# A change to a kernel

A Trainium2 kernel in Tile. Each change is traced through the code before it is run; then its result is given, and at the end why.

## The inputs

From the reference program:

~~~python
D_MODEL = 1024
BATCH = 1
SEQ = 256
DEPTH = 2
GRID_W = 64
CTX_LEN = 256
N_MIXERS = 3
N_POOL_LAYERS = len(range(0, DEPTH, N_MIXERS))
N_DIFF_LAYERS = len(range(1, DEPTH, N_MIXERS))
N_NAT_LAYERS = len(range(2, DEPTH, N_MIXERS))
D_FF = ((8 * D_MODEL // 3 + 255) // 256) * 256
N_MOD = 9
POOL_WINDOWS = (2, 4, 8, 16)
POOL_GROUPS = len(POOL_WINDOWS)
POOL_GW = D_MODEL // POOL_GROUPS
DIFF_HEADS = 8
DIFF_HD = D_MODEL // DIFF_HEADS // 2
NAT_HEADS = 16
NAT_HD = D_MODEL // NAT_HEADS
NAT_WIN_ROWS = 8
NAT_WIN_COLS = 16
ROPE_THETA = 10000.0
Q_BLOCK = 128
NORM_EPS = 1e-6
HEAD_DIM = 64
N_A_LAYERS = DEPTH // 2
N_B_LAYERS = DEPTH - N_A_LAYERS
MEM_LEN = 256
MEM_HEADS = 4
MEM_W = MEM_HEADS * HEAD_DIM
RWKV_HEADS = (D_MODEL - MEM_W) // HEAD_DIM
RWKV_W = RWKV_HEADS * HEAD_DIM
DECAY_LORA = 64
AAA_LORA = 64
GATE_LORA = 128
RWKV_SHIFT_W = 3 * RWKV_W + DECAY_LORA + AAA_LORA + GATE_LORA
A_IN_W = RWKV_SHIFT_W + MEM_W
DIL_GROUP_HEADS = 4
BLOCK = 128
def setup_inputs(seed=0):
    out = dict(first_inputs(seed))
    for name, value in second_inputs(seed + 1).items():
        if name != "x":
            out[name + "_2"] = value
    return out
def setup_inputs(seed=0):
    import zlib
    import numpy as np
    out = dict(_drawn_inputs(seed))
    spreads = {}
    factors = {'ffn_pre_norm_2': 4.526,
     'mix_norm_2': 3.098,
     'ffn_post_norm_2': 5.571,
     'mem_norm_2': 8.0,
     'mem_q_norm_2': 8.0,
     'mem_k_norm_2': 8.0,
     'a_w_up_2': 4.593,
     'a_a0_2': 3.288,
     'a_kk_scale_2': 51.008,
     'a_k_a_2': 5.88,
     'a_lnx_g_2': 26.386,
     'a_lnx_b_2': 53.551,
     'b_q_norm_2': 8.0,
     'kv_norm_2': 8.0,
     'kv_k_norm_2': 8.0,
     'rel_bias_2': 12.093}
    for name, (base, spread) in spreads.items():
        noise = np.random.default_rng([zlib.crc32(name.encode()), seed]).standard_normal(out[name].shape)
        drawn = base * np.exp(spread * noise) if base else spread * noise
        out[name] = __import__('jax').numpy.asarray(drawn.astype(out[name].dtype))
    for name, factor in factors.items():
        out[name] = (out[name] * factor).astype(out[name].dtype)
    return out
~~~

## The kernel

This version passes the check below. Parts that the changes do not touch are left out, as marked.

~~~python
import math
from contextlib import ExitStack
import concourse.bass as bass
import concourse.tile as tile
from concourse import mybir
from concourse._compat import with_exitstack
F32 = mybir.dt.float32
F32R = mybir.dt.float32r
I32 = mybir.dt.int32
U8 = mybir.dt.uint8
AF = mybir.ActivationFunctionType
ALU = mybir.AluOpType
AX = mybir.AxisListType
PSUM = bass.MemoryType.PSUM
DRAM = bass.MemoryType.DRAM
D = 1024
NC = 8
T = 256
FF = 2816
HALF = 11
EPS = 1e-6
LNX_EPS = 64e-5
LAM_INIT = 0.8 - 0.6 * math.exp(-0.3)
CONSTS = {1: [("perm", 128), ("cos", 256), ("sin", 256)],
          2: [("blk", 128), ("blk2", 2), ("smask", 256), ("gmask", 128), ("xmask", 128), ("eye", 64), ("hsel", 128)]}
NCONST = {i: sum(w for _, w in c) for i, c in CONSTS.items()}
MAGIC = 0x5F3759DF
class Core:
    def __init__(self, ctx, tc, a):
        self.tc, self.nc, self.a = tc, tc.nc, a
        self.ctx, self.scopes, self.pages, self.banks = ctx, [None] * 3, {}, {}
        self.beside = None
        self.cst = self.pool("cst", 1)
        self.res = self.pool("res", 1)
        self.smp = self.pool("smp", 2)
        self.drp = self.pool("drp", 1, space=DRAM)
        self.rawp, self.whp, self.wlp = self.pool("rawp", 2), self.pool("whp", 3), self.pool("wlp", 3)
        nc = self.nc
        self.ones = self.cst.tile([128, 128], F32, name="ones")
        nc.vector.memset(self.ones, 1.0)
        self.magic = self.cst.tile([128, 1], I32, name="magic")
        nc.vector.memset(self.magic, MAGIC)
    def pool(self, name, bufs, ctx=None, **k):
        return (ctx or self.ctx).enter_context(self.tc.tile_pool(name=name, bufs=bufs, **k))
    def stage(self, name, banks, level=2, **bufs):
        for n in range(2, level - 1, -1):
            if self.scopes[n] is not None:
                self.scopes[n].close()
                self.scopes[n] = None
        sc = self.scopes[level] = ExitStack()
        self.pages.update({r: self.pool(r + name, b, sc) for r, b in bufs.items()})
        self.banks.update({r: (self.pool("m" + r + name, b, sc, space=PSUM), r) for r, b in banks.items()})
    def close(self):
        for n in range(2, -1, -1):
            if self.scopes[n] is not None:
                self.scopes[n].close()
# ... lines 57 to 69 left out
    def load_first(self):
        nc = self.nc
        self.vecs = self.cst.tile([128, NV], F32, name="vecs")
        nc.sync.dma_start(out=self.vecs, in_=self.a["vecs"])
        self.ident = self.cst.tile([128, 128], F32, name="ident")
        nc.sync.dma_start(out=self.ident, in_=self.a["ident"])
    def side(self, **bufs):
        if self.beside is not None:
            self.beside.close()
        self.beside = ExitStack()
        self.pages.update({r: self.pool(r + "side", b, self.beside, side="right") for r, b in bufs.items()})
    def page(self, dt=F32, name="pg", n=512, role=None):
        role = role or ("g" if n > 272 else "hp")
        return self.pages[role].tile([128, n], dt, tag=role, name=name)
    def bank(self, name, role="s", n=512):
        pool, tag = self.banks[role]
        return pool.tile([128, n], F32, tag=tag, name=name)
    def mm(self, name):
        return self.bank(name, "m")
    def ms(self, name):
        return self.bank(name, "s")
    def sm(self, shape, name="sm", tag=None):
        return self.smp.tile(shape, F32, tag=tag or name, name=name)
    def wblk(self, src, n):
        nc = self.nc
        raw = self.rawp.tile([128, 2048], F32, tag="raw", name="raw")
        nc.sync.dma_start(out=raw[:, :n], in_=src)
        hi = self.whp.tile([128, 2048], F32R, tag="hi", name="whi")
        lo = self.wlp.tile([128, 2048], F32R, tag="lo", name="wlo")
        h = n // 2
        for s in (slice(0, h), slice(h, n)):
            nc.scalar.copy(out=hi[:, s], in_=raw[:, s])
            nc.vector.tensor_sub(lo[:, s], raw[:, s], hi[:, s].bitcast(F32))
        return hi, lo
    def mac3(self, out, wh, wl, xh, xl, start, stop):
        mmul = self.nc.tensor.matmul
        mmul(out, lhsT=wh, rhs=xh, start=start, stop=False)
        mmul(out, lhsT=wh, rhs=xl, start=False, stop=False)
        mmul(out, lhsT=wl, rhs=xh, start=False, stop=stop)
    def split(self, hi, lo, x):
        self.nc.scalar.copy(out=hi, in_=x)
        self.nc.vector.tensor_sub(lo, x, hi.bitcast(F32))
    def scaled_split(self, hi, lo, x, col):
        self.nc.scalar.mul(out=hi, in_=x, mul=col)
        self.nc.vector.scalar_tensor_tensor(out=lo, in0=x, scalar=col, in1=hi.bitcast(F32), op0=ALU.mult, op1=ALU.subtract)
    def rsqrt(self, out, v, n, tag="rs", times=1.0):
        nc = self.nc
        y = self.sm([128, n], tag + "_y")
        u = self.sm([128, n], tag + "_u")
        p = self.sm([128, n], tag + "_p")
        vi, yi = v.bitcast(I32), y.bitcast(I32)
        stt, tt = nc.vector.scalar_tensor_tensor, nc.vector.tensor_tensor
        nc.vector.tensor_scalar(out=yi, in0=vi, scalar1=1, scalar2=None, op0=ALU.logical_shift_right)
        nc.vector.tensor_sub(yi, self.magic.to_broadcast([128, n]), yi)
        tt(out=u, in0=y, in1=y, op=ALU.mult)
        tt(out=u, in0=u, in1=v, op=ALU.mult)
        stt(out=p, in0=u, scalar=-10 / 3, in1=u, op0=ALU.add, op1=ALU.mult)
        stt(out=y, in0=p, scalar=5.0, in1=y, op0=ALU.add, op1=ALU.mult)
        stt(out=u, in0=y, scalar=-27 / 1024 * times, in1=y, op0=ALU.mult, op1=ALU.mult)
        tt(out=u, in0=u, in1=v, op=ALU.mult)
        stt(out=out, in0=u, scalar=9 / 16 * times, in1=y, op0=ALU.add, op1=ALU.mult)
    def squares(self, x, scale=None, more=0.0):
        nc = self.nc
        acc = self.page(name="acc", n=256, role="st")
        for k in range(NC):
            q = self.page(name="sq", n=256, role="st") if k else acc
            nc.scalar.activation(out=q, in_=x[k], func=AF.Square, scale=scale(k) if scale else 1.0)
            if k == 1 and more:
                nc.vector.scalar_tensor_tensor(out=acc, in0=acc, scalar=more, in1=q, op0=ALU.add, op1=ALU.add)
            elif k:
                nc.vector.tensor_add(acc, acc, q)
        return acc
    def token_sums(self, ps, acc):
        for t in range(2):
            self.nc.tensor.matmul(ps[:, t:t + 1], lhsT=acc[:, t * 128:(t + 1) * 128], rhs=self.ones[:, 0:1], start=True, stop=True)
    def spread(self, r):
        nc = self.nc
        dg = self.page(name="dg", n=256, role="st")
        for t in range(2):
            nc.vector.tensor_scalar(out=dg[:, t * 128:(t + 1) * 128], in0=self.ident, scalar1=r[:, t:t + 1], scalar2=None, op0=ALU.mult)
        pb = self.ms("rbp")
        nc.tensor.matmul(pb[:, 0:T], lhsT=self.ones, rhs=dg, start=True, stop=True)
        rb = self.page(name="rb", n=256, role="st")
        nc.scalar.copy(out=rb, in_=pb[:, 0:T])
        return rb
    def stats(self, x, bc=True):
        nc = self.nc
        acc = self.squares(x, more=EPS * D / 128)
        ps = self.ms("ssp")
        self.token_sums(ps, acc)
        r = self.sm([128, 2], "st_r")
        self.rsqrt(r, ps[:, 0:2], 2, times=math.sqrt(D))
        return r, self.spread(r) if bc else None
    def norm_twice(self, s):
        nc = self.nc
        g = self.sm([128, NC], "fpg")
        nc.vector.tensor_tensor(out=g, in0=self.vec("final_g", 0, NC), in1=self.vec("ffn_pre_norm", 0, NC), op=ALU.mult)
        x = self.gained(s, lambda k: g[:, k:k + 1])
        acc = [self.squares(s), self.squares(s, lambda k: self.vec("final_g", k))]
        ps = self.ms("ssp")
        for i in range(2):
# ... lines 171 to 182 left out
        rb = self.spread(r)
        for k in range(NC):
            nc.vector.scalar_tensor_tensor(out=s[k], in0=s[k], scalar=self.vec("final_g", k), in1=rb, op0=ALU.mult, op1=ALU.mult)
        return x, rb2
    def modulate(self, s, i, rb, A, B, xh, xl, sl=None):
        nc = self.nc
        sl = sl or slice(i * T, i * T + T)
        for k in range(NC):
            h = self.page(name="h", n=256)
            nc.vector.scalar_tensor_tensor(out=h, in0=s[k][i], scalar=A(k), in1=rb, op0=ALU.mult, op1=ALU.mult)
            nc.scalar.activation(out=xh[k][:, sl], in_=h, func=AF.Identity, bias=B(k))
            nc.vector.scalar_tensor_tensor(out=xl[k][:, sl], in0=h, scalar=B(k), in1=xh[k][:, sl].bitcast(F32), op0=ALU.add, op1=ALU.subtract)
    def swiglu_in(self, w, j, k0, xh, xl, gh, gl, sl):
        nc = self.nc
        n = sl.stop - sl.start
        wh, wl = w
        pg, pu = self.mm("pg_"), self.bank("pu_", "f")
        for g, ps in ((0, pg), (1, pu)):
# ... lines 201 to 203 left out
        sg = self.page(name="sg", n=n)
        nc.scalar.activation(out=sg[:, :n], in_=pg[:, :n], func=AF.Silu)
        nc.vector.tensor_tensor(out=sg[:, :n], in0=sg[:, :n], in1=pu[:, :n], op=ALU.mult)
        nc.scalar.copy(out=gh[:, sl], in_=sg[:, :n])
# ... lines 208 to 212 left out
        def take(n):
            for _ in range(min(n, len(fill))):
                fill.pop(0)()
        parts = [slice(0, T), slice(T, 2 * T)]
        for half in range(2):
            g = {}
            def w1(j):
                g[j] = self.page(F32R, "gh"), self.page(F32R, "gl")
                return self.wblk(w_in[half * HALF + j], 2048)
# ... lines 222 to 239 left out
            def p2(d, w, sl):
                n = sl.stop - sl.start
                ps = self.mm("py")
                for k in range(HALF):
                    c = slice(k * 128, k * 128 + 128)
                    self.mac3(ps[:, :n], w[0][:, c], w[1][:, c], g[k][0][:, sl], g[k][1][:, sl], k == 0, k == HALF - 1)
                for i, q in enumerate(parts):
                    if q.start >= sl.start and q.stop <= sl.stop:
                        o = slice(q.start - sl.start, q.stop - sl.start)
                        nc.vector.scalar_tensor_tensor(out=s[d][i], in0=ps[:, o], scalar=gate(d, i), in1=s[d][i], op0=ALU.mult, op1=ALU.add)
# ... lines 250 to 261 left out
    def ada_setup(self):
        nc = self.nc
        cc = self.sm([128, NC, 2], "cc")
        nc.sync.dma_start(out=cc, in_=self.a["cc"])
        self.sc = self.own.tile([128, NC, 32], F32, name="sc")
        nc.vector.memset(self.sc, 0.0)
        nc.scalar.activation(out=self.sc[:, :, 0:2], in_=cc, func=AF.Silu)
        self.pick = self.own.tile([128, 2, 32], F32, name="pick")
        nc.vector.memset(self.pick, 0.0)
        for i in range(2):
            nc.vector.memset(self.pick[:, i, i:i + 1], 1.0)
        self.mod = [self.own.tile([128, 72, 2], F32, name=f"mod{l}") for l in range(2)]
    def ada_product(self, ps, c, x, start, stop):
        n = x.shape[1] // 4
        for j in range(4):
            xj = x.rearrange("p (u j c) -> p j u c", j=4, c=256)[:, j]
            self.nc.tensor.matmul(ps[32 * j:32 * j + 32, :n], lhsT=c, rhs=xj, start=start, stop=stop, tile_position=(0, 32 * j))
    def ada_cols(self, l, m, ps, units=1):
        nc = self.nc
        row = self.page(name="adr")
        nc.scalar.copy(out=row[:, :units * T], in_=ps[:, :units * T])
# ... lines 283 to 291 left out
    def ada_start(self):
        pools = [(self.rawp, "raw"), (self.whp, "hi"), (self.wlp, "lo")]
        ps = self.bank("adp", "ad")
        for k in range(NC):
            pool, tag = pools[k % 3]
            raw = pool.tile([128, 2048], F32, tag=tag, name="araw")
            self.nc.sync.dma_start(out=raw, in_=self.a["ada_w"][0, k * 128:(k + 1) * 128, 0:2048])
            self.ada_product(ps, self.sc[:, k, :], raw, k == 0, k == NC - 1)
            if k == NC - 1:
                self.ada_cols(0, 0, ps, 2)
            yield
    def ada_steps(self, l, m, direct=False):
        nc = self.nc
        box = {}
# ... lines 306 to 328 left out
    def vec(self, name, i=0, n=1):
        o = VEC[name] + i
        return self.vecs[:, o:o + n]
    def mcol(self, l, m):
        t = self.mod[l]
        return lambda k, i: t[:, m * 8 + k, i:i + 1]
    def scale_cols(self, l, n, m, name):
        t = self.own.tile([128, NC, 2], F32, name=name)
        g = self.vec("norm_g", (l * 3 + n) * 8, 8).rearrange("p (k o) -> p k o", o=1)
        self.nc.vector.scalar_tensor_tensor(out=t, in0=self.mod[l][:, m * 8:m * 8 + 8, :], scalar=1.0,
                                            in1=g.to_broadcast([128, NC, 2]), op0=ALU.add, op1=ALU.mult)
        return lambda k, i: t[:, k, i:i + 1]
    def gate_cols(self, l, m, name):
        t = self.own.tile([128, NC, 2], F32, name=name)
        self.nc.vector.tensor_scalar(out=t, in0=self.mod[l][:, m * 8:m * 8 + 8, :], scalar1=0.5, scalar2=None, op0=ALU.mult)
        return lambda k, i: t[:, k, i:i + 1]
# ... lines 345 to 359 left out
    def pool_tokens(self, s, i, z, coef):
        nc = self.nc
        for d in range(NC):
            ps = self.bank("pps", "f")
            bd = self.band[d // 2]
            for t, c in ((0, slice(0, T)), (1, slice(96, T))):
                nc.tensor.matmul(ps[:, c], lhsT=z[t, d // 4][:, (d % 4) * 128:(d % 4) * 128 + 128], rhs=bd[:, t * T + c.start:t * T + T], start=t == 0, stop=t == 1)
            nc.vector.scalar_tensor_tensor(out=s[d][i], in0=ps[:, :T], scalar=coef(d, i), in1=s[d][i], op0=ALU.mult, op1=ALU.add)
    def diff_attention(self, s, xh, xl, norm1, wqkv, wo, gate):
        nc = self.nc
        LI = LAM_INIT
# ... lines 371 to 378 left out
        nlam = self.own.tile([128, 1], F32, name="nlam")
        nc.vector.tensor_sub(nlam, le[:, 1:2], le[:, 0:1])
        nc.vector.tensor_scalar(out=nlam, in0=nlam, scalar1=-LI, scalar2=None, op0=ALU.add)
        subg = self.own.tile([128, 1], F32, name="subg")
        nc.vector.tensor_scalar(out=subg, in0=self.vec("diff_subln_g"), scalar1=1.0 - LI, scalar2=None, op0=ALU.mult)
        def rope(out, ps):
            x = self.page(name="rx", n=256, role="qt")
            nc.scalar.copy(out=x, in_=ps)
            pr = self.mm("prot")
            nc.tensor.matmul(pr[:, :T], lhsT=self.perm, rhs=x, start=True, stop=True)
            t = self.page(name="rt", n=256, role="qt")
            nc.vector.tensor_tensor(out=t, in0=pr[:, :T], in1=self.sin, op=ALU.mult)
            nc.vector.tensor_tensor(out=x, in0=x, in1=self.cos, op=ALU.mult)
            nc.vector.tensor_add(out, x, t)
        def fm(ps, w, e, sl):
            for k in range(NC):
                c = slice(k * 256 + e * 128, k * 256 + e * 128 + 128)
                self.mac3(ps, w[0][:, c], w[1][:, c], xh[k][:, sl], xl[k][:, sl], k == 0, k == NC - 1)
        def tm(ps, w, t):
            for k in range(NC):
                c = slice(k * 256, k * 256 + 256)
                sl = slice(t * 128, t * 128 + 128)
                self.mac3(ps, xh[k][:, sl], xl[k][:, sl], w[0][:, c], w[1][:, c], k == 0, k == NC - 1)
# ... lines 402 to 498 left out
    def first_block(self, s, loads):
        nc, a = self.nc, self.a
        def run(steps):
            for f in steps:
                f()
        w_in = lambda l, n: a["ffn_w_in"][l * 2 + n]
        w_out = lambda l, n: a["ffn_w_out"][l * 2 + n]
        st = {}
# ... lines 507 to 520 left out
        def parts(l, n, m):
            A, B = self.scale_cols(l, n, m + 1, f"A{l}{n}"), self.mcol(l, m)
            x = [[self.page(F32R, "x" + p, role="x") for _ in range(NC)] for p in "hl"]
            return (lambda i: self.modulate(s, i, st[i][1], lambda k: A(k, i), lambda k: B(k, i), *x), *x)
        def mixed(i):
            A, B = self.scale_cols(0, 1, 4, f"A01{i}"), self.mcol(0, 3)
            p = [self.page(F32R, "ph", role="x") for _ in range(NC)]
            self.modulate(s, i, st[i][1], lambda k: A(k, i), lambda k: B(k, i), [t[:, 0:T] for t in p], [t[:, T:2 * T] for t in p], slice(0, T))
            return p
        box = {}
        def post(*l):
            def f(i):
                st[i] = self.stats([t[i] for t in s])
                if i == 0:
                    box["x"] = parts(*l) if l else mixed(0)
                    if l:
                        box["x"][0](0)
            return f
        for l in range(2):
# ... lines 540 to 545 left out
            if l == 0:
# ... lines 547 to 550 left out
                co = self.own.tile([128, NC, 2], F32, name="pco")
# ... lines 552 to 560 left out
            else:
# ... lines 562 to 566 left out
                A, B = self.scale_cols(1, 2, 7, "A12"), self.mcol(1, 6)
# ... lines 568 to 573 left out
    def gained(self, s, gain, role="x", shift=None):
        out = []
        for k in range(NC):
            n = T + 2 if shift else T
            p = self.page(F32R, "xg", 2 * n, role=role)
            hi, lo = p[:, 0:n], p[:, n:2 * n]
            if shift:
                self.split(hi[:, T:n], lo[:, T:n], shift(k).to_broadcast([128, 2]))
            self.scaled_split(hi[:, 0:T], lo[:, 0:T], s[k], gain(k))
            out.append((hi, lo))
        return out
    def fm(self, ps, w, e, x, n=NC, wc=256):
        for k in range(n):
            c = slice(k * wc + e * 128, k * wc + e * 128 + 128)
            self.mac3(ps, w[0][:, c], w[1][:, c], *x[k], k == 0, k == n - 1)
    def tm(self, ps, w, t, x):
        for k in range(NC):
            c = slice(k * 256, k * 256 + 256)
            xt = [q[:, t * 128:t * 128 + 128] for q in x[k]]
            self.mac3(ps, *xt, w[0][:, c], w[1][:, c], k == 0, k == NC - 1)
    def ffn_one(self, s, x, rb, w_in, w_out, gate=None, parts=1, mid=None):
        nc = self.nc
        n = x[0][0].shape[1]
# ... lines 597 to 660 left out
    def query(self, ps, gain, ss, i, role, tmp=None):
        nc = self.nc
        q = self.page(name="qz", n=256, role=role)
        nc.scalar.mul(out=q, in_=ps, mul=gain)
        sq = self.page(name="qs", n=256, role=tmp)
        nc.scalar.square(out=sq, in_=ps)
        for t in range(2):
            nc.tensor.matmul(ss[:, t, 2 * i:2 * i + 2], lhsT=sq[:, t * 128:t * 128 + 128], rhs=self.blk2, start=True, stop=True)
        return q
# ... lines 670 to 686 left out
    def rwkv_mix(self, s, kv):
        nc, a = self.nc, self.a
        x = self.gained(s, lambda k: self.vec("mix_norm", k))
        r, rb = self.stats(s)
        lora = [self.page(name="lora", role="lora") for _ in range(3)]
        for i in range(3):
            nc.gpsimd.dma_start(out=lora[i], in_=a["lora"][:, i * 512:i * 512 + 512])
        up = lambda c: lora[c // 4][:, (c % 4) * 128:(c % 4) * 128 + 128]
        wa0 = self.sm([128, 12], "wa0")
        nc.vector.tensor_scalar(out=wa0, in0=self.vec("a_w0", 0, 12), scalar1=0.5, scalar2=None, op0=ALU.mult)
        mu1 = self.sm([128, 20], "mu1")
        nc.vector.tensor_scalar(out=mu1, in0=self.vec("a_shift_mu", 0, 20), scalar1=-1.0, scalar2=1.0, op0=ALU.mult, op1=ALU.add)
        w_in = a["a_w_in"]
        own = lambda name, n: self.pages["bd"].tile([128, n], F32, tag=name, name=name)
        bd = [own(f"bd{t}", 512) for t in "abk"]
        ar = [own(f"ar{z}", 768) for z in range(3)]
        for t in bd:
            nc.gpsimd.memset(t, 0.0)
        for t in ar:
            nc.gpsimd.tensor_copy(t.rearrange("p (n j) -> p n j", n=4)[:, :, 128:192],
                                  self.eye.rearrange("p (o i) -> p o i", o=1).to_broadcast([128, 4, 64]))
        lead = ["m", "l", "l", "cw", "cy", "m", "l", "l"]
        def project(c, wb):
            ps = self.bank("prw", lead.pop(0) if lead else "m")
            self.fm(ps[:, :T], wb, c % 2, x)
            return ps[:, 0:T]
        def shifted(c, wb):
            ps = project(c, wb)
            p = self.page(name="pr", n=256)
            nc.vector.tensor_tensor(out=p, in0=ps, in1=rb, op=ALU.mult)
            o = self.page(name="pj", n=256, role="pj")
            nc.scalar.mul(out=o, in_=p, mul=mu1[:, c:c + 1])
            nc.vector.scalar_tensor_tensor(out=o[:, 1:T], in0=p[:, 0:T - 1], scalar=self.vec("a_shift_mu", c), in1=o[:, 1:T], op0=ALU.mult, op1=ALU.add)
            return o
        wb = self.wblk(w_in[9], 2048)
        wa, gl = shifted(18, wb), shifted(19, wb)
        wz = self.page(name="wz", role="wz")
        nc.gpsimd.memset(wz, 0.0)
        nc.scalar.activation(out=wz[0:64, 0:T], in_=wa[0:64, :], func=AF.Tanh)
        nc.scalar.copy(out=wz[64:128, T:2 * T], in_=wa[64:128, :])
        nc.scalar.activation(out=gl, in_=gl, func=AF.Tanh, scale=0.5)
        nc.vector.tensor_scalar(out=gl, in0=gl, scalar1=1.0, scalar2=0.5, op0=ALU.add, op1=ALU.mult)
        raw, y = {}, {}
        ws = {}
        def load(c):
            if c % 2 == 0:
                ws[c // 2] = [self.wblk(w_in[n + c // 2], 2048) for n in (3, 0, 6)]
            raw[c] = [shifted(n + c, w) for n, w in zip((6, 0, 12), ws[c // 2])]
        def pair(c):
            return self.rwkv_pair(c, *raw[c], wz, gl, wa0, up, bd, ar[c % 3], y)
        ys = {}
        def part(i):
            p = self.page(F32R, "ym", role="x")
            ys[i] = p[:, 0:T], p[:, T:2 * T]
            return ys[i]
        def memory():
            wq = self.wblk(w_in[10], 2048)
            gain = self.query_gain("mem_q_norm", "mem_k_norm", 0)
            ssq = self.ms("ssq")
            sq3 = ssq[:, 0:8].rearrange("p (t n) -> p t n", t=2)
            qz = [self.query(project(20 + e, wq), gain, sq3, e, "pj") for e in range(2)]
            sc = self.query_scale(sq3, r, 4, "mq")
            for p in range(2):
                self.mem_pair(p, qz[p], sc[:, :, 2 * p:2 * p + 2], kv, part(6 + p), "g", "s", "m", ("x", "x", "hp"))
# ... lines 751 to 773 left out
    def rwkv_pair(self, c, k0, r0, v0, wa, gl, wa0, up, bd, ar, y):
        nc = self.nc
        mm = nc.tensor.matmul
        H = [slice(0, 64), slice(64, 128)]
        E0 = math.exp(-0.5)
        v4 = lambda t: t.rearrange("p (n i) -> p n i", n=4)
        tmp = lambda name, n=256, role="tm": self.page(name=name, n=n, role=role)
        hp = lambda name, role: v4(tmp(name, 256, role))
        wide = lambda name, role: v4(tmp(name, 512, role))
        bc = lambda m, w=64: m.rearrange("p (o i) -> p o i", o=1).to_broadcast([128, 4, w])
        sel = lambda t: (lambda h, n: t[h, n, :])
        tt = nc.vector.tensor_tensor
        stt = nc.vector.scalar_tensor_tensor
        bdA, bdB, bdK = (v4(t) for t in bd)
        ar = v4(ar)
        sg = self.page(name="sgm", role="sg")
        pz = self.ms("pz")
        mm(pz, lhsT=up(c), rhs=wa, start=True, stop=True)
        for i in range(2):
            nc.scalar.activation(out=sg[:, i * T:i * T + T], in_=pz[:, i * T:i * T + T], func=AF.Tanh, scale=0.5, bias=wa0[:, 6 * i + c:6 * i + c + 1])
        nc.vector.tensor_scalar(out=sg, in0=sg, scalar1=1.0, scalar2=0.5, op0=ALU.add, op1=ALU.mult)
        cs, aa = sg[:, 0:T], sg[:, T:2 * T]
        nc.vector.tensor_tensor_scan(cs, self.smask, cs, 0.0, ALU.mult, ALU.add)
        kk = tmp("kk")
# ... lines 798 to 809 left out
        nc.scalar.copy(out=rt[0:2, :], in_=kn[0:2, 0:T])
        P = tmp("P", 260).rearrange("p (n i) -> p n i", n=4)
# ... lines 812 to 816 left out
        nc.vector.tensor_copy(pc, P[:, :, 64])
        mm(kn[:, T:2 * T], lhsT=self.hsel[0:2, :], rhs=rt[0:2, :], start=True, stop=True)
        tt(out=kk, in0=kk, in1=kn[:, T:2 * T], op=ALU.mult)
        al, rh = ar[:, :, 0:64], ar[:, :, 64:128]
        stt(out=al, in0=v4(kk), scalar=-1.0, in1=P[:, :, 0:64], op0=ALU.mult, op1=ALU.mult)
        for i, h in enumerate(H):
            nc.scalar.copy(out=bdA[h, :, 64 * i:64 * i + 64], in_=al[h])
        nc.gpsimd.tensor_tensor(out=rh, in0=v4(r0), in1=P[:, :, 1:65], op=ALU.mult)
        tt(out=kk, in0=kk, in1=aa, op=ALU.mult)
        for i, h in enumerate(H):
            tt(out=bdB[h, :, 64 * i:64 * i + 64], in0=v4(kk)[h], in1=pinv[h], op=ALU.mult)
        nc.vector.tensor_scalar(out=aa, in0=aa, scalar1=-1.0, scalar2=self.vec("a_k_a", c), op0=ALU.add, op1=ALU.mult)
        stt(out=k0, in0=aa, scalar=1.0, in1=k0, op0=ALU.add, op1=ALU.mult)
        for i, h in enumerate(H):
            tt(out=bdK[h, :, 64 * i:64 * i + 64], in0=v4(k0)[h], in1=pinv[h], op=ALU.mult)
        def products(name, d):
            ps = self.bank(name, "g", 1024)
            for n in range(4):
                o = (n // 2) * 512 + (n % 2) * 192
                mm(ps[:, o:o + 192], lhsT=d[:, n, :], rhs=ar[:, n, :], start=True, stop=True)
            p4 = ps.rearrange("p (a r) -> p a r", a=2)[:, :, 0:384].rearrange("p a (b j) -> p a b j", b=2)
            return [p4[:, :, :, 64 * i:64 * i + 64] for i in range(3)]
        q4 = lambda t: t.rearrange("p (a b) i -> p a b i", a=2)
        g4 = lambda i: self.gmask[:, 64 * i:64 * i + 64].rearrange("p (o w i) -> p o w i", o=1, w=1).to_broadcast([128, 2, 2, 64])
# ... lines 841 to 844 left out
        X, TQ, QT = wide("X", "xq"), wide("TQ", "tq"), wide("QT", "xq")
        tt(out=X, in0=v4(px), in1=bc(self.xmask, 128), op=ALU.mult)
        nc.scalar.copy(out=TQ, in_=bc(self.ident, 128))
        nc.scalar.copy(out=QT, in_=bc(self.ident, 128))
        xt, rb, tb = products("pgb", bdB)
        for i, h in enumerate(H):
            nc.vector.copy_predicated(q4(TQ)[h, :, :, 64 * i:64 * i + 64],
                                      lev(0)[h, 64 * i:64 * i + 64].rearrange("p (o w i) -> p o w i", o=1, w=1).to_broadcast([64, 2, 2, 64]), xt[h])
        nc.vector.copy_predicated(QT, bc(lev(6), 128), X)
        n1, bt, m2, n2, kt, vt = (hp(n, "sc") for n in ("n1", "bt", "m2", "n2", "kt", "vt"))
        tt(out=q4(n1), in0=rb, in1=g4(1), op=ALU.mult)
        nc.scalar.copy(out=q4(bt), in_=tb)
        xk, rk, tk = products("pgk", bdK)
        tt(out=q4(m2), in0=xk, in1=g4(0), op=ALU.mult)
        tt(out=q4(n2), in0=rk, in1=g4(1), op=ALU.mult)
        nc.scalar.copy(out=q4(kt), in_=tk)
        pv = self.ms("pgv")
        for n in range(4):
            for h in H:
                mm(pv[h, n * 64:n * 64 + 64], lhsT=v0[h, n * 64:n * 64 + 64], rhs=self.ident[h, h], start=True, stop=True)
        nc.scalar.copy(out=vt, in_=v4(pv[:, 0:T]))
        stt(out=k0, in0=r0, scalar=self.vec("a_r_k", c), in1=k0, op0=ALU.mult, op1=ALU.mult)
        mm(pv[:, T:2 * T], lhsT=self.blk, rhs=k0, start=True, stop=True)
        bv = tmp("bv", 256, "sc")
        tt(out=bv, in0=pv[:, T:2 * T], in1=v0, op=ALU.mult)
        yield
        for lv in range(1, 6):
# ... lines 872 to 877 left out
            for n in range(4):
                mm(pd[:, n * 128:n * 128 + 128], lhsT=QT[:, n, :], rhs=z[:, n, :], start=True, stop=True)
            nc.vector.copy_predicated(TQ, bc(lev(lv), 128), v4(pd))
            if lv < 5:
                pe = self.bank("pel", "l")
                for n in range(4):
                    nc.tensor.transpose(pe[:, n * 128:n * 128 + 128], TQ[:, n, :], self.ident)
                nc.scalar.copy(out=QT, in_=v4(pe))
        yield
        A, R, M2, N1, N2, V, BT, KT = (sel(t) for t in (al, rh, m2, n1, n2, vt, bt, kt))
        pw, py = self.bank("pw", "cw"), self.bank("py", "cy")
        W, U, Y, S = (lambda n, p=p, o=o: p[:, o + n * 64:o + n * 64 + 64] for p in (pw, py) for o in (0, T))
        TT = lambda h, n: TQ[h, n, h]
        yt, ysum = hp("yt", "yt"), self.sm([128, 4], "ysu")
        sm = lambda name, n=4: self.sm([128, n], name)
        st = None
        for n in range(4):
            for h in H:
                if st is not None:
                    mm(W(n)[h], lhsT=A(h, n), rhs=st[h], start=True, stop=False)
                mm(W(n)[h], lhsT=M2(h, n), rhs=V(h, n), start=st is None, stop=True)
            w = self.sm([128, 64], "rw")
            nc.vector.tensor_copy(w, W(n))
            for h in H:
                mm(U(n)[h], lhsT=TT(h, n), rhs=w[h], start=True, stop=True)
            u = self.sm([128, 64], "ru")
            nc.vector.tensor_copy(u, U(n))
            if n < 3:
                for h in H:
                    mm(S(n)[h], lhsT=BT(h, n), rhs=u[h], start=True, stop=False)
                    mm(S(n)[h], lhsT=KT(h, n), rhs=V(h, n), start=False, stop=True)
                ns = self.sm([128, 64], "rs")
                if st is None:
                    nc.vector.tensor_scalar(out=ns, in0=S(n), scalar1=pc[:, n:n + 1], scalar2=None, op0=ALU.mult)
                else:
                    sp = self.sm([128, 64], "rsp")
                    nc.scalar.mul(out=sp, in_=st, mul=pc[:, n:n + 1])
                    stt(out=ns, in0=S(n), scalar=pc[:, n:n + 1], in1=sp, op0=ALU.mult, op1=ALU.add)
            for h in H:
                mm(Y(n)[h], lhsT=N1(h, n), rhs=u[h], start=True, stop=False)
                if st is not None:
                    mm(Y(n)[h], lhsT=R(h, n), rhs=st[h], start=False, stop=False)
                mm(Y(n)[h], lhsT=N2(h, n), rhs=V(h, n), start=False, stop=True)
            nc.scalar.activation(out=yt[:, n], in_=Y(n), func=AF.Identity, accum_out=ysum[:, n:n + 1])
            st = ns
        mean, var = sm("ymn"), sm("yvr")
        nc.vector.tensor_scalar(out=mean, in0=ysum, scalar1=-1.0 / 64, scalar2=None, op0=ALU.mult)
        sq = hp("ysq", "yt")
        for n in range(4):
            nc.scalar.activation(out=sq[:, n], in_=yt[:, n], func=AF.Square, bias=mean[:, n:n + 1], accum_out=var[:, n:n + 1])
        nc.vector.tensor_scalar(out=var, in0=var, scalar1=1.0 / 64, scalar2=LNX_EPS, op0=ALU.mult, op1=ALU.add)
        self.rsqrt(var, var, 4, "rv")
# ... lines 930 to 938 left out
        tt(out=o, in0=o, in1=bv, op=ALU.add)
        tt(out=o, in0=o, in1=pf[:, T:2 * T], op=ALU.mult)
        y[c] = o
    def memory_in(self, l, role, raw=None):
        nc = self.nc
        ms = [self.page(name="mem", role=raw) for _ in range(4)]
        for i in range(4):
            nc.sync.dma_start(out=ms[i], in_=self.a["mem"][:, 2 * i:2 * i + 2, :])
        mk = [ms[k // 2][:, (k % 2) * T:(k % 2) * T + T] for k in range(NC)]
        return self.gained(mk, lambda k: self.vec("mem_norm", l * 8 + k), role), self.stats(mk, bc=False)[0]
    def memory_w(self, l):
        return [self.wblk(self.a["mem_w_kv"][l][b], 2048) for b in range(2)]
    def memory_kv(self, w, x, r, tmp=None, bank="s"):
        return self.head_kv(x, r, w, 1, "mkv", tmp, bank)
    def query_gain(self, q, k, l):
        g = self.sm([128, 1], "qg")
        self.nc.vector.tensor_tensor(out=g, in0=self.vec(q, l), in1=self.vec(k, l), op=ALU.mult)
        return g
    def shared_kv(self, s):
        x = self.gained(s, lambda k: self.vec("kv_norm", k))
        r, _ = self.stats(s, bc=False)
        return self.head_kv(x, r, self.a["kv_w"], 3, "dkv")
    def bias_setup(self):
        nc, a = self.nc, self.a
        L = 383
# ... lines 964 to 971 left out
        ps = self.ms("pbias")
# ... lines 973 to 975 left out
        self.skew = self.drp.tile([12, 128, L], F32, name="skew")
        nc.gpsimd.dma_start(out=self.skew, in_=ok[0:12, 0:L].rearrange("p (o l) -> p o l", o=1).to_broadcast([12, 128, L]))
    def bias_pages(self):
        flat = self.skew.rearrange("h c l -> (h c l)")
        bt = [self.page(name="bt", n=768, role="bt") for _ in range(4)]
        for h in range(12):
            o = h * 128 * 383 + 127
            src = flat[o:o + 128 * 382].rearrange("(p c) -> p c", c=382)[:, 0:T]
            self.nc.gpsimd.dma_start(out=bt[h % 4][:, h // 4 * T:h // 4 * T + T], in_=src)
        return bt
    def dil_mix(self, s, kv, mem, bt, x, r):
        nc, a = self.nc, self.a
        gd = self.query_gain("b_q_norm", "kv_k_norm", 0)
        gm = self.query_gain("mem_q_norm", "mem_k_norm", 1)
        q, sc = {}, {}
# ... lines 991 to 1036 left out
        def memory(p, y):
            self.mem_pair(p, q[6 + p], sc[6 + p], mkv, y, "d", "pt", "po", ("dx", "dt", "ao"), 1024)
# ... lines 1039 to 1057 left out
    def pair_out(self, po, l, y, role, bank):
        nc = self.nc
        rl = self.sm([128, 4], "rl")
        nc.vector.reciprocal(rl, l)
        o = self.page(name="ao", n=256, role=role)
        nc.vector.tensor_tensor(out=o.rearrange("p (t h d) -> p h t d", h=2, d=64), in0=po[:, 0:T].rearrange("p (h t d) -> p h t d", t=2, d=64),
                                in1=rl.rearrange("p (h t o) -> p h t o", t=2, o=1).to_broadcast([128, 2, 2, 64]), op=ALU.mult)
        pt = self.bank("aot", bank)
        for t in range(2):
            nc.tensor.transpose(pt[:, t * 128:t * 128 + 128], o[:, t * 128:t * 128 + 128], self.ident)
        self.split(*y, pt[:, 0:T])
    def mem_pair(self, p, q, sc, kv, y, d, pt, po, roles, n_page=512):
        nc = self.nc
        kt, v = kv[0][0], kv[1][0]
        ps = self.bank("mps", d, 1024)
        ps = [ps[:, 0:512], ps[:, 512:1024]]
# ... lines 1074 to 1100 left out
    def second_block(self, s, mem):
        a = self.a
        def parts(n, role):
            p = [self.page(F32R, "ym", role=role) for _ in range(n)]
            return [(t[:, 0:T], t[:, T:2 * T]) for t in p]
# ... lines 1106 to 1108 left out
        post = lambda l: self.ffn_one(s, *normed("ffn_post_norm", l), a["post_w_in"][l], a["post_w_out"][l])
        self.stage("2", {}, level=0, x=8, st=5, mkv=2, cs=1, lv=1)
        self.load_consts(2)
        self.stage("ffn3", dict(m=2, s=2, f=4), g=24, hp=6)
        w = self.memory_w(0)
        x = self.norm_twice(s)
        mkv = self.memory_kv(w, *mem)
        pre(0, x, self.bias_setup)
        self.side()
        self.stage("rwkv", dict(m=1, s=1, g=1, l=2, cw=1, cy=1), hp=2, y=6, lora=3, yt=3, sg=1, pj=12, tm=11, wz=1, tq=3, xq=4, z=2, sc=19, bd=1)
        self.rwkv_mix(s, mkv)
        self.stage("dil", dict(m=2), level=1, dkv=6, bt=4, mx=8)
        self.stage("ffn4", dict(s=2, f=4), hp=6, g=24)
        post(0)
        bt = self.bias_pages()
        kv = self.shared_kv(s)
        mem = self.memory_in(1, "mx")
# ... lines 1126 to 1132 left out
VECS = [("norm_g", 48), ("ada_b", 144), ("pool_scale", 8), ("final_g", 8), ("diff_subln_g", 1), ("diff_lam", 4),
# ... lines 1134 to 1136 left out
QORDER = (0, 2, 4, 1, 3, 5, 6, 7)
VEC, NV = {}, 0
# ... lines 1139 to 1142 left out
def model_kernel(ctx, tc, a, out):
    nc = tc.nc
    with tc.manual_schedule(engines={mybir.EngineType.SP}):
        c = Core(ctx, tc, a)
        c.stage("1", dict(m=2, s=2), level=0, x=16, st=7, cs=1)
        c.own = c.pool("own", 1, c.scopes[0])
        c.ada_setup()
        c.load_first()
        sx = c.res.tile([128, NC, T], F32, name="sx")
        sc = c.pool("sctx", 1, c.scopes[0]).tile([128, NC, T], F32, name="sc")
# ... lines 1153 to 1159 left out
def _layout(i):
    import numpy as np
    def cols(v):
        return np.ascontiguousarray(v.reshape(-1, 128).T)
    def blocks(w, n=256):
        k, m = w.shape
        return np.ascontiguousarray(w.reshape(k // 128, 128, m // n, n).transpose(2, 1, 0, 3).reshape(m // n, 128, -1))
    def pairs(w):
        return np.ascontiguousarray(w.reshape(8, 128, 2, 22, 128).transpose(3, 1, 0, 2, 4).reshape(22, 128, 2048))
    def halves(w):
        return np.ascontiguousarray(w.reshape(2, 11, 128, 8, 128).transpose(0, 3, 2, 1, 4).reshape(16, 128, 1408))
    def fmaj(x):
        return np.ascontiguousarray(x.reshape(256, 8, 128).transpose(2, 1, 0))
# ... lines 1173 to 1246 left out
        lo, hi = np.clip(t - w // 2, 0, 255), np.clip(t - w // 2 + w - 1, 0, 255)
# ... lines 1248 to 1259 left out
def kernel(**inputs):
# ... lines 1261 to 1265 left out
    a = {n: nc.dram_tensor("in_" + n, v.shape, mybir.dt.from_np(v.dtype), kind="ExternalInput").ap() for n, v in arrays.items()}
    out = nc.dram_tensor("out_0", (128, NC, T), F32, kind="ExternalOutput").ap()
# ... lines 1268 to 1273 left out
~~~

## The check

Each version is built for the chip and then run in the instruction-level simulator with its race detector on. The run must end, and the outputs must be finite and agree with the reference within bounds. A version can fail by a data race, a semaphore race, a deadlock, NaN or inf, wrong values, a read of memory that it has not written, or a refusal by the build. The simulator fills memory that was never written with NaN and refuses most reads of bytes that still belong to an earlier tile. Tile gives a tile its slot at its first write; tiles of one tag take their slots in the order in which the code first writes them, while other ready work may be reordered; a deadlock over slots is found when the kernel is built.

## Change 1, to the kernel above

~~~diff
--- before.py
+++ after.py
@@ -38,6 +38,10 @@
         nc = self.nc
         self.ones = self.cst.tile([128, 128], F32, name="ones")
         nc.vector.memset(self.ones, 1.0)
+        self.pick = self.cst.tile([128, 2, 32], F32, name="pick")
+        nc.vector.memset(self.pick, 0.0)
+        for i in range(2):
+            nc.vector.memset(self.pick[:, i, i:i + 1], 1.0)
         self.magic = self.cst.tile([128, 1], I32, name="magic")
         nc.vector.memset(self.magic, MAGIC)
     def pool(self, name, bufs, ctx=None, **k):
@@ -96,9 +100,11 @@
         nc.sync.dma_start(out=raw[:, :n], in_=src)
         hi = self.whp.tile([128, 2048], F32R, tag="hi", name="whi")
         lo = self.wlp.tile([128, 2048], F32R, tag="lo", name="wlo")
-        h = n // 2
-        for s in (slice(0, h), slice(h, n)):
-            nc.scalar.copy(out=hi[:, s], in_=raw[:, s])
+        for i in range(4):
+            s = slice(i * n // 4, (i + 1) * n // 4)
+            if i % 2 == 0:
+                p = slice(i * n // 4, (i + 2) * n // 4)
+                nc.scalar.copy(out=hi[:, p], in_=raw[:, p])
             nc.vector.tensor_sub(lo[:, s], raw[:, s], hi[:, s].bitcast(F32))
         return hi, lo
     def mac3(self, out, wh, wl, xh, xl, start, stop):
@@ -128,20 +134,24 @@
         stt(out=u, in0=y, scalar=-27 / 1024 * times, in1=y, op0=ALU.mult, op1=ALU.mult)
         tt(out=u, in0=u, in1=v, op=ALU.mult)
         stt(out=out, in0=u, scalar=9 / 16 * times, in1=y, op0=ALU.add, op1=ALU.mult)
-    def squares(self, x, scale=None, more=0.0):
+    def squares(self, x, scale=None, more=0.0, apart=0):
         nc = self.nc
         acc = self.page(name="acc", n=256, role="st")
+        out = [acc]
         for k in range(NC):
             q = self.page(name="sq", n=256, role="st") if k else acc
             nc.scalar.activation(out=q, in_=x[k], func=AF.Square, scale=scale(k) if scale else 1.0)
-            if k == 1 and more:
+            if k >= NC - apart:
+                out.append(q)
+            elif k == 1 and more:
                 nc.vector.scalar_tensor_tensor(out=acc, in0=acc, scalar=more, in1=q, op0=ALU.add, op1=ALU.add)
             elif k:
                 nc.vector.tensor_add(acc, acc, q)
-        return acc
-    def token_sums(self, ps, acc):
-        for t in range(2):
-            self.nc.tensor.matmul(ps[:, t:t + 1], lhsT=acc[:, t * 128:(t + 1) * 128], rhs=self.ones[:, 0:1], start=True, stop=True)
+        return out
+    def token_sums(self, ps, parts):
+        for i, q in enumerate(parts):
+            for t in range(2):
+                self.nc.tensor.matmul(ps, lhsT=q[:, t * 128:(t + 1) * 128], rhs=self.pick[:, t, 0:2], start=i + t == 0, stop=i == len(parts) - 1 and t == 1)
     def spread(self, r):
         nc = self.nc
         dg = self.page(name="dg", n=256, role="st")
@@ -152,11 +162,11 @@
         rb = self.page(name="rb", n=256, role="st")
         nc.scalar.copy(out=rb, in_=pb[:, 0:T])
         return rb
-    def stats(self, x, bc=True):
-        nc = self.nc
-        acc = self.squares(x, more=EPS * D / 128)
+    def stats(self, x, bc=True, apart=0):
+        nc = self.nc
+        acc = self.squares(x, more=EPS * D / 128, apart=apart)
         ps = self.ms("ssp")
-        self.token_sums(ps, acc)
+        self.token_sums(ps[:, 0:2], acc)
         r = self.sm([128, 2], "st_r")
         self.rsqrt(r, ps[:, 0:2], 2, times=math.sqrt(D))
         return r, self.spread(r) if bc else None
@@ -266,10 +276,6 @@
         self.sc = self.own.tile([128, NC, 32], F32, name="sc")
         nc.vector.memset(self.sc, 0.0)
         nc.scalar.activation(out=self.sc[:, :, 0:2], in_=cc, func=AF.Silu)
-        self.pick = self.own.tile([128, 2, 32], F32, name="pick")
-        nc.vector.memset(self.pick, 0.0)
-        for i in range(2):
-            nc.vector.memset(self.pick[:, i, i:i + 1], 1.0)
         self.mod = [self.own.tile([128, 72, 2], F32, name=f"mod{l}") for l in range(2)]
     def ada_product(self, ps, c, x, start, stop):
         n = x.shape[1] // 4
@@ -530,7 +536,7 @@
         box = {}
         def post(*l):
             def f(i):
-                st[i] = self.stats([t[i] for t in s])
+                st[i] = self.stats([t[i] for t in s], apart=2)
                 if i == 0:
                     box["x"] = parts(*l) if l else mixed(0)
                     if l:
@@ -698,9 +704,9 @@
         nc.vector.tensor_scalar(out=mu1, in0=self.vec("a_shift_mu", 0, 20), scalar1=-1.0, scalar2=1.0, op0=ALU.mult, op1=ALU.add)
         w_in = a["a_w_in"]
         own = lambda name, n: self.pages["bd"].tile([128, n], F32, tag=name, name=name)
-        bd = [own(f"bd{t}", 512) for t in "abk"]
-        ar = [own(f"ar{z}", 768) for z in range(3)]
-        for t in bd:
+        bd = [[own(f"bd{t}", 512) for t in "bk"] + [own(f"bd{t}{z}", 512) for t in ("a", "r", "m2", "n1", "n2", "bt", "kt")] for z in range(2)]
+        ar = [own(f"ar{z}", 768) for z in range(1)]
+        for t in bd[0] + bd[1][2:]:
             nc.gpsimd.memset(t, 0.0)
         for t in ar:
             nc.gpsimd.tensor_copy(t.rearrange("p (n j) -> p n j", n=4)[:, :, 128:192],
@@ -733,7 +739,7 @@
                 ws[c // 2] = [self.wblk(w_in[n + c // 2], 2048) for n in (3, 0, 6)]
             raw[c] = [shifted(n + c, w) for n, w in zip((6, 0, 12), ws[c // 2])]
         def pair(c):
-            return self.rwkv_pair(c, *raw[c], wz, gl, wa0, up, bd, ar[c % 3], y)
+            return self.rwkv_pair(c, *raw[c], wz, gl, wa0, up, bd[c % 2], ar[c % 1], y)
         ys = {}
         def part(i):
             p = self.page(F32R, "ym", role="x")
@@ -784,7 +790,7 @@
         sel = lambda t: (lambda h, n: t[h, n, :])
         tt = nc.vector.tensor_tensor
         stt = nc.vector.scalar_tensor_tensor
-        bdA, bdB, bdK = (v4(t) for t in bd)
+        bdB, bdK, bdA, bdR, M2, N1, N2, BT, KT = (v4(t) for t in bd)
         ar = v4(ar)
         sg = self.page(name="sgm", role="sg")
         pz = self.ms("pz")
@@ -822,6 +828,8 @@
         for i, h in enumerate(H):
             nc.scalar.copy(out=bdA[h, :, 64 * i:64 * i + 64], in_=al[h])
         nc.gpsimd.tensor_tensor(out=rh, in0=v4(r0), in1=P[:, :, 1:65], op=ALU.mult)
+        for i, h in enumerate(H):
+            nc.scalar.copy(out=bdR[h, :, 64 * i:64 * i + 64], in_=rh[h])
         tt(out=kk, in0=kk, in1=aa, op=ALU.mult)
         for i, h in enumerate(H):
             tt(out=bdB[h, :, 64 * i:64 * i + 64], in0=v4(kk)[h], in1=pinv[h], op=ALU.mult)
@@ -851,13 +859,20 @@
             nc.vector.copy_predicated(q4(TQ)[h, :, :, 64 * i:64 * i + 64],
                                       lev(0)[h, 64 * i:64 * i + 64].rearrange("p (o w i) -> p o w i", o=1, w=1).to_broadcast([64, 2, 2, 64]), xt[h])
         nc.vector.copy_predicated(QT, bc(lev(6), 128), X)
-        n1, bt, m2, n2, kt, vt = (hp(n, "sc") for n in ("n1", "bt", "m2", "n2", "kt", "vt"))
-        tt(out=q4(n1), in0=rb, in1=g4(1), op=ALU.mult)
-        nc.scalar.copy(out=q4(bt), in_=tb)
+        def halves(t):
+            return [(h, q4(t)[h, :, :, 64 * i:64 * i + 64]) for i, h in enumerate(H)]
+        for h, o in halves(N1):
+            tt(out=o, in0=rb[h], in1=g4(1)[h], op=ALU.mult)
+        for h, o in halves(BT):
+            nc.scalar.copy(out=o, in_=tb[h])
         xk, rk, tk = products("pgk", bdK)
-        tt(out=q4(m2), in0=xk, in1=g4(0), op=ALU.mult)
-        tt(out=q4(n2), in0=rk, in1=g4(1), op=ALU.mult)
-        nc.scalar.copy(out=q4(kt), in_=tk)
+        for h, o in halves(M2):
+            tt(out=o, in0=xk[h], in1=g4(0)[h], op=ALU.mult)
+        for h, o in halves(N2):
+            tt(out=o, in0=rk[h], in1=g4(1)[h], op=ALU.mult)
+        for h, o in halves(KT):
+            nc.scalar.copy(out=o, in_=tk[h])
+        vt = hp("vt", "sc")
         pv = self.ms("pgv")
         for n in range(4):
             for h in H:
@@ -884,28 +899,23 @@
                     nc.tensor.transpose(pe[:, n * 128:n * 128 + 128], TQ[:, n, :], self.ident)
                 nc.scalar.copy(out=QT, in_=v4(pe))
         yield
-        A, R, M2, N1, N2, V, BT, KT = (sel(t) for t in (al, rh, m2, n1, n2, vt, bt, kt))
         pw, py = self.bank("pw", "cw"), self.bank("py", "cy")
         W, U, Y, S = (lambda n, p=p, o=o: p[:, o + n * 64:o + n * 64 + 64] for p in (pw, py) for o in (0, T))
-        TT = lambda h, n: TQ[h, n, h]
         yt, ysum = hp("yt", "yt"), self.sm([128, 4], "ysu")
         sm = lambda name, n=4: self.sm([128, n], name)
         st = None
         for n in range(4):
-            for h in H:
-                if st is not None:
-                    mm(W(n)[h], lhsT=A(h, n), rhs=st[h], start=True, stop=False)
-                mm(W(n)[h], lhsT=M2(h, n), rhs=V(h, n), start=st is None, stop=True)
+            if st is not None:
+                mm(W(n), lhsT=bdA[:, n, :], rhs=st, start=True, stop=False)
+            mm(W(n), lhsT=M2[:, n, :], rhs=vt[:, n, :], start=st is None, stop=True)
             w = self.sm([128, 64], "rw")
             nc.vector.tensor_copy(w, W(n))
-            for h in H:
-                mm(U(n)[h], lhsT=TT(h, n), rhs=w[h], start=True, stop=True)
+            mm(U(n), lhsT=TQ[:, n, :], rhs=w, start=True, stop=True)
             u = self.sm([128, 64], "ru")
             nc.vector.tensor_copy(u, U(n))
             if n < 3:
-                for h in H:
-                    mm(S(n)[h], lhsT=BT(h, n), rhs=u[h], start=True, stop=False)
-                    mm(S(n)[h], lhsT=KT(h, n), rhs=V(h, n), start=False, stop=True)
+                mm(S(n), lhsT=BT[:, n, :], rhs=u, start=True, stop=False)
+                mm(S(n), lhsT=KT[:, n, :], rhs=vt[:, n, :], start=False, stop=True)
                 ns = self.sm([128, 64], "rs")
                 if st is None:
                     nc.vector.tensor_scalar(out=ns, in0=S(n), scalar1=pc[:, n:n + 1], scalar2=None, op0=ALU.mult)
@@ -913,11 +923,10 @@
                     sp = self.sm([128, 64], "rsp")
                     nc.scalar.mul(out=sp, in_=st, mul=pc[:, n:n + 1])
                     stt(out=ns, in0=S(n), scalar=pc[:, n:n + 1], in1=sp, op0=ALU.mult, op1=ALU.add)
-            for h in H:
-                mm(Y(n)[h], lhsT=N1(h, n), rhs=u[h], start=True, stop=False)
-                if st is not None:
-                    mm(Y(n)[h], lhsT=R(h, n), rhs=st[h], start=False, stop=False)
-                mm(Y(n)[h], lhsT=N2(h, n), rhs=V(h, n), start=False, stop=True)
+            mm(Y(n), lhsT=N1[:, n, :], rhs=u, start=True, stop=False)
+            if st is not None:
+                mm(Y(n), lhsT=bdR[:, n, :], rhs=st, start=False, stop=False)
+            mm(Y(n), lhsT=N2[:, n, :], rhs=vt[:, n, :], start=False, stop=True)
             nc.scalar.activation(out=yt[:, n], in_=Y(n), func=AF.Identity, accum_out=ysum[:, n:n + 1])
             st = ns
         mean, var = sm("ymn"), sm("yvr")
@@ -1115,7 +1124,7 @@
         mkv = self.memory_kv(w, *mem)
         pre(0, x, self.bias_setup)
         self.side()
-        self.stage("rwkv", dict(m=1, s=1, g=1, l=2, cw=1, cy=1), hp=2, y=6, lora=3, yt=3, sg=1, pj=12, tm=11, wz=1, tq=3, xq=4, z=2, sc=19, bd=1)
+        self.stage("rwkv", dict(m=1, s=1, g=1, l=2, cw=1, cy=1), hp=2, y=6, lora=3, yt=2, sg=1, pj=10, tm=10, wz=1, tq=2, xq=4, z=2, sc=4, bd=1)
         self.rwkv_mix(s, mkv)
         self.stage("dil", dict(m=2), level=1, dkv=6, bt=4, mx=8)
         self.stage("ffn4", dict(s=2, f=4), hp=6, g=24)
~~~

### Trace

1. The diff, hunk by hunk.
- `__init__`: `pick` [128,2,32] moves from `own` to `cst`, with its memsets.
- `wblk`: ScalarE still copies halves, while VectorE subtracts in quarters. Tags `raw`, `hi`, `lo`.
- `squares`: gains `apart` and returns a list. Tag `st`.
- `token_sums`: accumulating matmuls over two PSUM columns with `pick` as rhs.
- `stats`: passes `apart` and `ps[:, 0:2]`.
- `ada_setup`: loses `pick`.
- `post` in `first_block`: `apart=2`.
- `rwkv_mix`: `bd` becomes two lists of nine tiles. `ar` shrinks to one. The memset list changes.
- `pair`: `bd[c % 2]`, `ar[c % 1]`.
- `rwkv_pair`: unpacks nine tiles, adds copies into `bdR`, and writes N1, BT, M2, N2, KT by halves. The recurrence uses 128-row matmuls.
- Stage `rwkv`: `yt` 3 to 2, `pj` 12 to 10, `tm` 11 to 10, `tq` 3 to 2, `sc` 19 to 4. `bd=1` stays.

2. `pick`. It is written in `Core.__init__`, before any `stats`. Column 0 of t=0 is `pick[:,0,0]`=1 and column 1 of t=1 is `pick[:,1,1]`=1, the rest 0. The pool `cst` outlives `own`, so the second block's `stats` also reads live bytes. Cost is 256 bytes per partition, against a tile formerly in `own`.

3. `wblk`, n=2048. i=0: s=0:512, p=0:1024, copy then subtract. i=1: s=512:1024, inside the part already copied. i=2: p=1024:2048. i=3: s=1536:2048. With n=1408 the quarters are 352, 704, 1056, 1408 and p ends at 704 and 1408. Every `hi` byte is written before its subtract in code, and Tile orders the cross-engine pair. Closed by `p = slice(i * n // 4, (i + 2) * n // 4)`.

4. `squares` and `token_sums`. With `apart=2`, k=0 is `acc`, k=1 adds with `more`, k=2..5 add, and k=6 and 7 are appended; three parts. Does the epsilon survive? k=1 is below NC-2=6, so yes. `token_sums`: first matmul i=0,t=0 has `start=True`. It writes column 0 with token sums of the first half and column 1 with zeros. Then t=1 adds 0 to column 0 and the second half to column 1. Stop falls at i=2,t=1. This is one group over one region, whose first matmul clears the bits, so accumulation is defined. With `apart=0` the list has one entry: two matmuls, the same result. Held `st` tiles at the peak are three parts plus a later `dg` and `rb`, under 7. `norm_twice` calls this in lines partly left out; what output slice it passes cannot be seen.

5. `rwkv_mix` tiles. The line is
`bd = [[own(f"bd{t}", 512) for t in "bk"] + [own(f"bd{t}{z}", 512) for t in (...)] for z in range(2)]`.
The outer comprehension runs z=0 and z=1, and the first inner list is evaluated in both trips. Its tag does not contain z. Thus z=0 makes tiles tagged `bdb` and `bdk`, and z=1 makes two more tile objects with the same tags `bdb` and `bdk`. The other seven have distinct tags `bda0`.. and `bda1`...
The pool is `self.pages["bd"]`, from `bd=1` in the stage line: one slot per tag. Call the four tiles B0, K0, B1, K1. B0 and B1 must share a single slot.

6. Who writes them? `for t in bd[0] + bd[1][2:]` memsets B0 and K0 but not B1 and K1. So B0 takes the `bdb` slot at the memset. B1's first write is in pair 1: `tt(out=bdB[h, :, 64 * i:64 * i + 64], ...)`, since `pair(c)` passes `bd[c % 2]`.

7. When does B0 leave its slot? A tile's release depends on all its accessors. B0 is passed for c=0, 2, 4, and `raw`, `y` and the 12-chunk heads give six pairs, c=0..5. B0's accessors therefore include pair 2's and pair 4's writes of `bdB` and their `products("pgb", bdB)`. B1's first write, in pair 1, must wait for these.

8. Can pairs 2 and 4 run ahead of pair 1, letting the wait end? Question: what ties pair 2 to pair 1? `ar[c % 1]` is always `ar[0]`, one tile. Pair 1 issues `mm(ps[:, o:o + 192], lhsT=d[:, n, :], rhs=ar[:, n, :], ...)` with d=B1, reading `ar`. Pair 2 writes `al` and `rh` in the same `ar`, so those writes wait for pair 1's product. Pair 2's product with B0 reads that new `ar`, so it waits too. The chain is:
- B1's first write (pair 1) waits for B0's release.
- B0's release waits for pair 2's product on B0.
- That product waits for pair 2's write of `ar`.
- That write waits for pair 1's product on B1 and `ar`.
- That product waits for B1's first write.
The cycle closes. No order of issue opens it, and it does not need the left-out driving loop of lines 751-773: if pairs are interleaved, the `ar` accesses still follow code order. Should pair 2 be traced before pair 1 in some interleaving, pair 4 or the mirror case still leaves B0 in use on both sides of a use of B1, because c=0,2,4 and 1,3,5 alternate. K0 and K1 make the same cycle.

9. A second fault sits behind it: B1's off-diagonal blocks. Pair 1 writes only `bdB[h, :, 64i:64i+64]`, while `products` reads `d[:, n, :]`, all 128 columns. As B1 is a separate tile with no memset, the off-diagonal bytes would be unwritten under that tile. That is met only if the slot is ever granted.

10. Recurrence. `W(n)` is [128,64], lhsT `M2[:, n, :]` is [128,128], rhs `vt[:, n, :]` is [128,64]. Off-diagonal blocks of M2, N1, N2, BT, KT, `bdA`, `bdR` are zeroed by memset for both z, and `halves` writes only diagonal blocks, so the 128-row product equals the two 64-row products. For n=0 `st` is None: M2 starts with `start=True`. For n=1, `bdA` starts and M2 follows with `start=False`. For n=3, S is skipped. W/U and Y/S groups sharing a bank run one after another: each closes before the next starts. `TQ[:, n, :]` needs zero off-diagonals: it begins as the identity, and level 0 writes diagonal blocks only. Later levels use masks from left-out constants, so that point stays open.

11. `bdR` copies read `rh`, written by GpSimd in SBUF, through ScalarE, which is legal; GpSimd touches no PSUM. The PSUM reads `rb[h]`, `tb[h]` are on VectorE and ScalarE, one PSUM input each.

12. Space. Old own tiles: 3*512+3*768 = 3840 words, 15360 bytes. New: 16 tags of 512 plus 768 = 8960 words, 35840 bytes. Growth is 20480. Savings: `sc` 15 KiB, `pj` 2 KiB, `yt` 1 KiB, `tm` about 1 KiB, `tq` 2 KiB, about 21 KiB. No growth overall. `sc` now visibly holds `vt` and `bv` per pair, so 4 covers two pairs on the printed lines.

13. Weighing. The slot cycle of step 8 is certain on every schedule and is met while the kernel is built, before any simulated read. The unwritten blocks of step 9 come after it. The forecast is a deadlock over the `bdb` slot (and likewise `bdk`).

Verdict before the run: it deadlocks (chance of passing: 4 in 100).

### Result

The version deadlocked.

~~~text
DeadlockException: Deadlock detected!
Tile qg_24995 (needed by I-24996, InstTensorTensor from kernel.py::964) is waiting for a slot of tag 'qg' (without tag= or offset=, a tile's tag is its name) of pool 'smp' (bufs=2); all of that tag's slots are held by qg_19207, qg_24993.
Tile bdb_16706 (needed by I-17259, InstTensorTensor from kernel.py::835) is waiting for a slot of tag 'bdb' (without tag= or offset=, a tile's tag is its name) of pool 'bdrwkv' (bufs=1); all of that tag's slots are held by bdb_16697.
Tile bdk_16707 (needed by I-17263, InstTensorTensor from kernel.py::839) is waiting for a slot of tag 'bdk' (without tag= or offset=, a tile's tag is its name) of pool 'bdrwkv' (bufs=1); all of that tag's slots are held by bdk_16698.
Tile pz_17715 (needed by I-17716, InstMatmult from kernel.py::797) is waiting for a slot of tag 's' of pool 'msrwkv' (bufs=1); all of that tag's slots are held by pgv_17300.
Tile whi_19199 (needed by I-19201, InstTensorCopy from kernel.py::107) is waiting for a slot of tag 'hi' of pool 'whp' (bufs=3); all of that tag's slots are held by whi_18112, whi_18122, whi_18132.
Tile pj_18167 (needed by I-18168, InstActivation from kernel.py::724) is waiting for a slot of tag 'pj' (without tag= or offset=, a tile's tag is its name) of pool 'pjrwkv' (bufs=10); all of that tag's slots are held by pj_16800, pj_16956, pj_16986, pj_17016, pj_17371, pj_17401, pj_17431, pj_17461, pj_17491, pj_17521.
Tile raw_19400 (needed by I-19401, InstDMACopy from kernel.py::100) is waiting for a slot of tag 'raw' (without tag= or offset=, a tile's tag is its name) of pool 'rawp' (bufs=2); all of that tag's slots are held by raw_19197, raw_19390.
Tile TQ_18067 (needed by I-18070, InstTensorCopy from kernel.py::855) is waiting for a slot of tag 'tq' of pool 'tqrwkv' (bufs=2); all of that tag's slots are held by TQ_17271, TQ_17774.
[cut]
~~~

## Trying a fix

Steps 5 to 8 found this fault: the message's bdb_16706 and bdk_16707 are their B1 and K1, waiting for the single slots that B0 and K0 (bdb_16697, bdk_16698) hold. One shared pair repairs it and matches the memset list; the message is cut.

~~~diff
--- before.py
+++ after.py
@@ -705,5 +705,6 @@
         w_in = a["a_w_in"]
         own = lambda name, n: self.pages["bd"].tile([128, n], F32, tag=name, name=name)
-        bd = [[own(f"bd{t}", 512) for t in "bk"] + [own(f"bd{t}{z}", 512) for t in ("a", "r", "m2", "n1", "n2", "bt", "kt")] for z in range(2)]
+        bk = [own(f"bd{t}", 512) for t in "bk"]
+        bd = [bk + [own(f"bd{t}{z}", 512) for t in ("a", "r", "m2", "n1", "n2", "bt", "kt")] for z in range(2)]
         ar = [own(f"ar{z}", 768) for z in range(1)]
         for t in bd[0] + bd[1][2:]:
~~~

Both lists now name the same two tiles, zeroed by `bd[0]`, so step 9's unwritten blocks vanish too. `bdB` and `bdK` are written and read before a pair's first yield, so reuse follows code order. No slot is added. The remaining risk is the left-out driving loop: `bd[c % 2]` needs pair c to finish in code before pair c+2 starts, and the reduced stage counts could hide another wait. Chance of passing: 85 in 100.

The patched version passed the check.

The run confirms that one shared `bdb` and `bdk` end the deadlock and that the stage counts of change 1 suffice as they stand; on a chip the patched version was not run. The patch cures the fault and keeps the whole change. Pair c+1's writes of `bdB` and `bdK` wait for pair c's products. Putting `z` into both names and clearing all of `bd[1]` would also end this slot cycle, but it costs 4096 bytes more per partition, more than the pools open in this stage leave free, so page counts would have to be cut too; it was not run.

## Why change 1 failed

The deciding rule comes from Tile: tiles of one tag share that pool's slots, and with one buffer the next tile gets the slot only after the last accessor of the tile before it. Before the change, `bd = [own(f"bd{t}", 512) for t in "abk"]` protected these lines: it made one tile per tag and gave it to every pair, so reuse needed ordinary read and write order and no second slot.

On a chip. The build stops while the instructions are being ordered, so no program exists and nothing reaches a chip.

The trace in hindsight. Steps 5 to 8 decided it and hold: the name without `z`, the memset that gives `bd[0]` the slots, and the single `ar` that ties pair 2 to pair 1. Step 8's remark on another tracing order was a guess that the verdict did not need.

The run of change 1 stopped before step 9's second fault could show; in the patched version the two tiles that both lists share are cleared through `bd[0]`. The patched version keeps the accumulating `token_sums`, the 128-row recurrence and the lowered page counts, so the points that steps 4 and 10 left open on left-out lines close for the simulator.

To carry over. When single tiles are turned into per-parity lists, evaluate each name for every trip: a tag without the loop index, in a pool with one buffer, gives two tiles one slot, and alternating use of both deadlocks when another dependency, here the single `ar`, keeps the first tile's later uses behind the second tile's. Check too that the bytes read through every new tile object are written through that object first.
